# A change to a kernel

A Trainium2 kernel in raw Bass. Each change is traced through the code before it is run; then its result is given, and at the end why.

## The inputs

From the reference program:

~~~python
D_MODEL = 1024
BATCH = 1
SEQ = 256
DEPTH = 1
CHUNK = 64
N_META = 16
Q_BLOCK = 128
ROPE_THETA = 10000.0
NORM_EPS = 1e-6
NEG_INF = -1e30
FOX_HEADS = 8
FOX_HEAD_DIM = 64
DSA_HEADS = 8
Q_RANK = 256
KV_RANK = 128
QK_NOPE_DIM = 64
QK_ROPE_DIM = 32
V_HEAD_DIM = 64
IDX_HEADS = 4
IDX_HEAD_DIM = 64
IDX_ROPE_DIM = 32
IDX_TOPK_MAX = 256
N_EXPERTS = 32
TOP_K = 4
D_EXPERT = D_MODEL
SWIGLU_ALPHA = 1.702
SWIGLU_LIMIT = 7.0
EXPERT_BLOCK = 128
FOX_WIDTH = FOX_HEADS * FOX_HEAD_DIM
DSA_WIDTH = DSA_HEADS * V_HEAD_DIM
IN_SPLITS = (FOX_WIDTH, FOX_WIDTH, FOX_WIDTH, FOX_HEADS, Q_RANK, KV_RANK, QK_ROPE_DIM, IDX_HEAD_DIM, IDX_HEADS, D_MODEL, D_MODEL)
D_IN = sum(IN_SPLITS)
kernel_name = 'hybrid_fox_dsa_moe_meta_layer'
_drawn_inputs = setup_inputs
def setup_inputs(seed: int = 0) -> dict:
    key = jax.random.key(seed)
    ks = jax.random.split(key, 24)
    f32 = jnp.float32
    L = DEPTH
    def nrm(k, shape, scale):
        return jax.random.normal(k, shape, f32) * scale
    def gain(k, shape):
        return 1.0 + 0.02 * jax.random.normal(k, shape, f32)
    return {
        'x': nrm(ks[0], (BATCH, SEQ, D_MODEL), 1.0),
        'meta_tokens': nrm(ks[1], (N_META, D_MODEL), 1.0),
        'norm_mix_g': gain(ks[2], (L, D_MODEL)),
        'w_in': nrm(ks[3], (L, D_MODEL, D_IN), D_MODEL ** -0.5),
        'b_forget': nrm(ks[4], (L, FOX_HEADS), 0.1),
        'q_norm_g': gain(ks[5], (L, Q_RANK)),
        'w_uq': nrm(ks[6], (L, Q_RANK, DSA_HEADS * (QK_NOPE_DIM + QK_ROPE_DIM)), Q_RANK ** -0.5),
        'kv_norm_g': gain(ks[7], (L, KV_RANK)),
        'w_uk': nrm(ks[8], (L, DSA_HEADS, QK_NOPE_DIM, KV_RANK), KV_RANK ** -0.5),
        'w_uv': nrm(ks[9], (L, DSA_HEADS, KV_RANK, V_HEAD_DIM), KV_RANK ** -0.5),
        'w_qidx': nrm(ks[10], (L, Q_RANK, IDX_HEADS * IDX_HEAD_DIM), Q_RANK ** -0.5),
        'kidx_ln_g': gain(ks[11], (L, IDX_HEAD_DIM)),
        'kidx_ln_b': nrm(ks[12], (L, IDX_HEAD_DIM), 0.02),
        'w_branch_a': nrm(ks[13], (L, FOX_WIDTH, D_MODEL), FOX_WIDTH ** -0.5),
        'w_branch_b': nrm(ks[14], (L, DSA_WIDTH, D_MODEL), DSA_WIDTH ** -0.5),
        'w_out': nrm(ks[15], (L, D_MODEL, D_MODEL), D_MODEL ** -0.5),
        'norm_ffn_g': gain(ks[16], (L, D_MODEL)),
        'w_router': nrm(ks[17], (L, D_MODEL, N_EXPERTS), D_MODEL ** -0.5),
        'b_router': nrm(ks[18], (L, N_EXPERTS), 0.01),
        'w_gate_up': nrm(ks[19], (L, N_EXPERTS, D_MODEL, 2 * D_EXPERT), D_MODEL ** -0.5),
        'b_gate_up': nrm(ks[20], (L, N_EXPERTS, 2 * D_EXPERT), 0.01),
        'w_down': nrm(ks[21], (L, N_EXPERTS, D_EXPERT, D_MODEL), D_EXPERT ** -0.5),
        'b_down': nrm(ks[22], (L, N_EXPERTS, D_MODEL), 0.01),
        'norm_final_g': gain(ks[23], (D_MODEL,)),
    }
def setup_inputs(seed=0):
    import zlib
    import numpy as np
    out = dict(_drawn_inputs(seed))
    spreads = {}
    factors = {'kv_norm_g': 3.241, 'b_gate_up': 8.0, 'b_down': 8.0, 'norm_final_g': 2.904}
    for name, (base, spread) in spreads.items():
        noise = np.random.default_rng([zlib.crc32(name.encode()), seed]).standard_normal(out[name].shape)
        drawn = base * np.exp(spread * noise) if base else spread * noise
        out[name] = jnp.asarray(drawn.astype(out[name].dtype))
    for name, factor in factors.items():
        out[name] = (out[name] * factor).astype(out[name].dtype)
    return out
~~~

## The kernel

This version passes the check below. Parts that the changes do not touch are left out, as marked.

~~~python
import concourse.bass as bass
from concourse import mybir
from contextlib import ExitStack
P = 128
D = 1024
SEQ = 256
META = 16
KEYS = META + SEQ
CH = D // P
HEADS = 8
HD = 64
NOPE, ROPE = 64, 32
QK = NOPE + ROPE
QRANK, KVRANK = 256, 128
IH, ID = 4, 64
# ... lines 16 to 25 left out
C_QA, C_KA, C_VA, C_MID = 0, 512, 1024, 1536
MID = 8 + QRANK + KVRANK + ROPE + ID + IH
# ... lines 28 to 31 left out
TILES = [(P, META), (P, META + P), (META, 0)]
WIDTH = [META + P, META + 2 * P]
K_ID, K_LT, K_ONE, K_FM, K_CM, K_IOTA, K_COS, K_SIN = 0, 128, 256, 384, 656, 928, 992, 1040
K_THR = 1088
KCOLS = 1092
SLOT = 2048
NSLOT = 8
MIX_LOADS = 24
GU_ROWS = 4
DN_ROWS = 2 * GU_ROWS
EWIDTH = GU_ROWS * 2 * D
ESLOT = 2 * NSLOT * SLOT // EWIDTH
GU_LOADS = CH // GU_ROWS
EXPERT_LOADS = GU_LOADS + 1
PASS_LOADS = EXPERTS * EXPERT_LOADS
# ... lines 47 to 54 left out
PIECE = 512
KEPT_FROM = (1, 2)
KEPT_PIECES = [(GU_ROWS - j) * 2 * D // PIECE for j in KEPT_FROM]
KEPT_BASE = (KEPT_PIECES[1], 0)
# ... lines 59 to 62 left out
HALVES = TURN_LOADS - GU_LOADS
LOAD_TURNS = (PASS_LOADS - ESLOT - REFILL_END) // TURN_LOADS
KEPT_LOAD = [GU_LOADS + EXPERT_LOADS * (KEPT_EXPERT + 2 * u - 1) + 1 for u in range(UNROLL)]
BIAS_TURN = KEPT_TURN + 1
LAST_READ = [("mid", 2)] * 2 + [("ka", 1), ("ka", 3), ("qa", 1), ("qa", 3)] + [("va", 2)] * 2 \
    + [("gate", 2 * m + 1) for m in range(8)] + [("ba", 3)] * 2 + [("bb", 3)] * 2 \
    + [None] * 2 + [("out", 1, 1)] * 2
V_MIX, V_FFN, V_Q, V_KV, V_ROWS = 0, 8, 16, 18, 19
LATENT = 32
def mixer_jobs():
    jobs = ["vec"]
    jobs += [("xT", 0, 0), ("xT", 0, 1), ("mid", 0), ("xT", 1, 0), ("xT", 1, 1), ("mid", 1)]
    jobs += [("xT", 2, 0), ("mid", 2), "vec2"]
# ... lines 76 to 97 left out
    jobs += [("bb", m) for m in range(4)]
    jobs += [("out", 0, 0), ("out", 0, 1), ("out", 1, 0), ("out", 1, 1)]
    jobs += [("hT", 0, 0), ("hT", 0, 1), ("hT", 1, 0), ("hT", 1, 1)]
# ... lines 101 to 107 stand in the diff
          norm_mix_g, norm_ffn_g, q_norm_g, kv_norm_g, w_router, b_router, w_gu, b_gu, w_dn, b_dn,
          norm_final_g, consts, out):
    f32, i32 = mybir.dt.float32, mybir.dt.int32
# ... lines 111 to 115 left out
    with ctx:
        def sb(name, cols, dt=f32):
            return ctx.enter_context(nc.sbuf_tensor(name, [P, cols], dt))
        def sem(name):
            return ctx.enter_context(nc.semaphore(name))
        ring = sb("ring", NSLOT * SLOT)
        kst = sb("kst", KCOLS)
        h1 = sb("h1", 2 * D)
        vT = sb("vT", V_ROWS)
# ... lines 125 to 128 left out
        st = sb("st", 64)
# ... lines 130 to 136 left out
        at = [0]
# ... lines 138 to 146 left out
        mid = take(3 * MID).rearrange("p (t n) -> p t n", t=3)
# ... lines 148 to 163 left out
        vraw = take(P)
        klng = take(ID)
        klnb = take(ID)
        at[0] = tail = 15936
# ... lines 168 to 170 left out
        xr = kcat[:, 0:CH * SEQ].rearrange("p (c k) -> p c k", c=CH)
# ... lines 172 to 175 left out
        pr = take(3 * KEYS)
# ... lines 177 to 181 left out
        more = arena[:, tail:tail + NSLOT * SLOT]
# ... lines 183 to 187 left out
        gbS = gbS.rearrange("p (c k) -> p c k", c=CH)
        qcat = qcat.rearrange("p (h k) -> p h k", h=HEADS)
        kcat = kcat.rearrange("p (h k) -> p h k", h=HEADS)
        isc = isc.rearrange("p (t k) -> p t k", t=2)
        wrk = wrk.rearrange("p (t k) -> p t k", t=2)
        selb = selb.rearrange("p (t k) -> p t k", t=2)
        gain = pr[0:GU_LOADS, 0:GU_ROWS * P]
        pr = pr.rearrange("p (t k) -> p t k", t=3)
        sm = sm.rearrange("p (t k) -> p t k", t=3)
        rel = rel.rearrange("p (t k) -> p t k", t=3)
        pT = [pT[:, n * 384:(n + 1) * 384] for n in range(4)]
        prm = [late[:, 512 + n * P:512 + (n + 1) * P] for n in range(2)]
        pM = [late[0:META, 1024 * n:1024 * n + 2 * SEQ].rearrange("p (u k) -> p u k", u=2) for n in range(2)]
        logf = logf.rearrange("p (a n) -> p a n", a=4)
        at[0] = 0
# ... lines 203 to 230 left out
        gT = kst[0:EXPERTS, K_LT:K_LT + 2 * P]
        yr = kst[:, K_FM:K_FM + 512]
# ... lines 233 to 236 left out
        ident = kst[:, K_ID:K_ID + P]
        ltri = kst[:, K_LT:K_LT + P]
        ones = kst[:, K_ONE:K_ONE + P]
        fmask = kst[:, K_FM:K_FM + KEYS]
        cmask = kst[:, K_CM:K_CM + KEYS]
        iota = kst[:, K_IOTA:K_IOTA + CAP]
        thr = kst[:, K_THR:K_THR + SEQ // CAP]
        cos = kst[:, K_COS:K_COS + 48].rearrange("p (t n) -> p t n", t=3)
        sin = kst[:, K_SIN:K_SIN + 48].rearrange("p (t n) -> p t n", t=3)
        psum = ctx.enter_context(nc.psum_tensor("psum", [P, 8 * 512], f32))
        bank = [psum[:, n * 512:(n + 1) * 512] for n in range(8)]
# ... lines 248 to 254 stand in the diff
        s_kst = sem("constants_loaded")
        s_bias = sem("biases_loaded")
        s_mixw = sem("small_mixer_weights_loaded")
# ... lines 258 to 262 left out
        slot_loaded = [sem(f"slot{n}_loaded") for n in range(NSLOT)]
        wide_loaded = [sem(f"wide_slot{n}_loaded") for n in range(ESLOT)]
        wide_used = [sem(f"wide_slot{n}_used") for n in range(ESLOT)]
        part_loaded = [sem(f"first_parts_of_slot{n}_loaded") for n in range(len(REFILL_PARTS))]
# ... lines 267 to 273 left out
        filled = [sem(f"bank{n}_filled") for n in range(ROT)]
        emptied = [sem(f"bank{n}_emptied") for n in range(ROT)]
# ... lines 276 to 310 left out
        s_rp = sem("router_partial_sums_ready")
        s_rc = sem("router_partial_sums_in_sbuf")
# ... lines 313 to 320 stand in the diff
        s_mask = sem("router_mask_ready")
        s_np = sem("pass_count_ready")
# ... lines 323 to 358 left out
        def job_bank(name):
            return bank[JOB[name] % ROT]
# ... lines 361 to 364 left out
        def fill_end(last, name):
            last.then_inc(filled[JOB[name] % ROT], 1)
# ... lines 367 to 370 left out
        def wait_emptied(eng, name):
            eng.wait_ge(emptied[JOB[name] % ROT], JOB[name] // ROT + 1)
        def slot_done(eng, tb, o):
            idx = GU_LOADS + o
            eng.wait_ge(wide_used[idx % ESLOT], tb * (QUARTERS * TURN_USES) + QUARTERS * (idx // ESLOT + 1))
        def cols(first, n):
            return slice(first, first + n) if isinstance(first, int) else bass.ds(first, n)
        def strided(row, c, j):
# ... lines 379 to 384 stand in the diff
        w_in_v = w_in[0].rearrange("(c p) n -> p c n", p=P)
        def load(sp, n, dst, src):
            if n >= NSLOT:
                wait_filled(sp, LAST_READ[n - NSLOT])
            sp.dma_start(dst, src).then_inc(slot_loaded[n % NSLOT], 16)
        def in_cols(sp, n, col, width):
            load(sp, n, slot(n)[:, 0:CH * width].rearrange("p (c n) -> p c n", c=CH),
                 w_in_v[:, :, col:col + width])
        def in_rows(sp, n, w, row):
            load(sp, n, slot(n).rearrange("p (k n) -> p k n", k=2),
                 w[0, row:row + 2 * P, :].rearrange("(k p) n -> p k n", p=P))
        def vector_rows(eng, dram, row, rows, loaded):
            eng.dma_start(vraw[row:row + rows, :], dram.rearrange("a (c p) -> (a c) p", p=P)).then_inc(loaded, 16)
# ... lines 398 to 411 stand in the diff
                in_cols(sp, 4 + k, C_QA + 256 * k, 256)
            for k in range(2):
                in_cols(sp, 6 + k, C_VA + 256 * k, 256)
            for k in range(4):
                in_cols(sp, 8 + k, C_GA + 256 * k, 256)
            for k in range(4):
                in_cols(sp, 12 + k, C_GB + 256 * k, 256)
# ... lines 419 to 424 left out
            def gate_up_rows(e, part):
                r = part * GU_ROWS * P
                return w_gu[0, cols(e, 1), r:r + GU_ROWS * P, :].rearrange("e (p j) n -> p (e j n)", j=GU_ROWS)
            def down_rows(e):
                return w_dn[0, cols(e, 1), :, :].rearrange("e (p j) n -> p (e j n)", j=DN_ROWS)
            def rows_of(idx_less, e0):
                m, part = divmod(idx_less, EXPERT_LOADS)
                return gate_up_rows(e0 + m, part) if part < GU_LOADS else down_rows(e0 + m - 1)
# ... lines 433 to 437 left out
            def whole_load(idx, base, e0):
                slot_free(idx, base)
                sp.dma_start(eslot(idx), rows_of(idx - GU_LOADS, e0)).then_inc(wide_loaded[idx % ESLOT], 16)
            def first_refill(base, passes):
                for n, parts in enumerate(REFILL_PARTS):
                    idx, per = ESLOT + n, QUARTERS // parts
                    for q in range(per, QUARTERS + 1, per):
                        if n == 0 and q == 1:
                            dst, src = (a[:, 0:QWIDTH].rearrange("p (h n) -> p h n", h=2)
                                        for a in (eslot(idx), rows_of(idx - GU_LOADS, 1)))
# ... lines 448 to 453 left out
                        part_of(idx, rows_of(idx - GU_LOADS, 1), q - per, q,
# ... lines 455 to 457 left out
            def last_loads(base):
                for idx in range(REFILL_END + LOAD_TURNS * TURN_LOADS, PASS_LOADS):
# ... lines 460 to 462 left out
                    rows = rows_of(idx - GU_LOADS, 1) if left else down_rows(EXPERTS - 1)
# ... lines 464 to 476 left out
            def loops_of_loads(b, base, first, last):
                with sp.Fori(first, last) as j:
# ... lines 479 to 517 left out
            def kept_pieces(n0, n1, u):
                col = KEPT_FROM[u] * 2 * D + PIECE * (n0 - KEPT_BASE[u])
                sp.dma_start(arena[:, kept_at[n0]:kept_at[n0] + PIECE * (n1 - n0)],
                             gate_up_rows(KEPT_EXPERT + 2 * u, 1)[:, col:col + PIECE * (n1 - n0)]).then_inc(s_kept, 16)
# ... lines 522 to 559 left out
            for n, col in enumerate(OUT_COLS):
                sp.wait_ge(s_fin, n + 1)
                sp.dma_start(out[0, 0:P, col], fin[:, 0, col]).then_inc(s_out, 16)
            sp.wait_ge(s_out, 64)
        @block.gpsimd
        def _(pool):
            nc.gpsimd.memset(st[:], 1.0).then_inc(s_clear, 1)
            nc.gpsimd.memset(mid[:, 2, :], 0.0).then_inc(s_clear, 1)
            nc.gpsimd.memset(late[:, 512:512 + 2 * P], 0.0).then_inc(s_clear, 1)
            vector_rows(pool, q_norm_g, LATENT, 2, s_vec2)
            vector_rows(pool, kv_norm_g, LATENT + V_KV - V_Q, 1, s_vec2)
            pool.wait_ge(slot_loaded[1], 16)
            for dst, src in ((bfor, b_forget), (klng, kln_g), (klnb, kln_b), (brt, b_router)):
                pool.dma_start(dst[:], src.broadcast_to([P, dst.shape[1]])).then_inc(s_late, 16)
            pool.dma_start(kst[:, P:KCOLS], consts[:, P:KCOLS]).then_inc(s_kst, 16)
# ... lines 575 to 580 left out
            pool.dma_start(wr[:].rearrange("p (b n) -> p b n", b=GU_LOADS),
                           w_router[0].rearrange("(b p j) e -> p b (j e)", p=P, j=GU_ROWS)).then_inc(s_wr, 16)
            for t in range(2):
                for n in range(2):
                    wait_filled(pool, ("xT", t, n))
            pool.wait_ge(s_clear, 3)
            nc.gpsimd.memset(qaT[HD:HD + 1, :, :], 1.0).then_inc(s_clear, 1)
            wait_emptied(pool, "FT")
            for h in range(HEADS):
# ... lines 590 to 598 stand in the diff
                sc.wait_ge(s_x[t], 16)
                src = h1[:, t * D:(t + 1) * D] if t < 2 else xs[0:META, 2 * D:3 * D]
                sc.activation(qtok[0:rows, 0, :], src, ACT.Square, accum_out=st[0:rows, t:t + 1]).then_inc(s_ss, 1)
# ... lines 602 to 612 left out
            for t in range(2):
                sc.wait_ge(s_xri, t + 1)
                wait_filled(sc, ("mid", t))
                empty_end(sc.activation(mid[:, t, :], job_bank(("mid", t))[:, 0:MID], ACT.Copy,
                                        scale=st[:, 3 + t:4 + t]), ("mid", t))
            sc.wait_ge(s_clear, 2)
            strips_out(("mid", 2), mid, MID // 4)
# ... lines 620 to 626 left out
            for t in range(3):
                wait_emptied(sc, ("mid", t))
            for t in range(2):
                sc.activation(rel[:, 0, 0:QRANK], mid[:, t, M_CQ:M_CQ + QRANK], ACT.Square,
                              accum_out=st[:, 8 + t:9 + t]).then_inc(s_mss, 1)
                sc.wait_ge(s_mss, t + 1)
            for t in range(3):
                sc.activation(rel[:, 0, 0:KVRANK], mid[:, t, M_CKV:M_CKV + KVRANK], ACT.Square,
# ... lines 635 to 653 left out
            def index_relu(n):
                t, h = divmod(n, IH)
# ... lines 656 to 683 left out
            def output_tile(n):
                sc.wait_ge(s_pv, 2 * n + 2)
                dst = (oaT if n < 2 else obT)[:, 2 * (n % 2):2 * (n % 2) + 2, :]
                sc.activation(dst, bank[6 + n % 2].rearrange("p (c k) -> p c k", c=2), ACT.Copy).then_inc(s_on, 1)
# ... lines 688 to 731 left out
            def pick_out(x, home, dst=pickgT):
                sc.wait_ge(s_pgf, x + 1)
                sc.activation(dst[0:CAP, :], bank[home][0:CAP, 0:2 * P], ACT.Copy)
                sc.activation(dst[CAP:2 * CAP, :], bank[home][0:CAP, 0:2 * P], ACT.Copy).then_inc(s_pgt, 1)
            def down_out(tb, o, home):
                slot_done(sc, tb, o)
                sc.activation(yr, bank[home], ACT.Copy).then_inc(s_y, 1)
# ... lines 739 to 755 left out
            with sc.Fori(0, n_pass) as b:
# ... lines 757 to 770 left out
                sc.activation(gT, bank[1][0:EXPERTS, 0:2 * P], ACT.Copy).then_inc(s_gT, 1)
# ... lines 772 to 788 left out
            for n, col in enumerate(OUT_COLS):
                sc.activation(fin[:, 1, col], fin[:, 1, col], ACT.Copy, scale=st[:, 31:32]).then_inc(s_fin1, 1)
                sc.wait_ge(s_fin1, n + 1)
                sc.dma_start(out[0, P:2 * P, col], fin[:, 1, col]).then_inc(s_out, 16)
        @block.vector
        def _(dve):
            v = nc.vector
            chain = [0]
            def link(ins):
                chain[0] += 1
                ins.then_inc(s_dch, 1)
                dve.wait_ge(s_dch, chain[0])
            def scaled(dst, src, vec, cols):
                return v.tensor_tensor(dst, src, vec.unsqueeze(2).broadcast_to([P] + cols), ALU.mult)
            def rope4(dst1, dst2, x1, x2, c, s, tmp):
# ... lines 804 to 807 left out
                link(v.tensor_tensor(d_, x2, c, ALU.mult))
                v.tensor_tensor(dst1, a, b_, ALU.subtract)
                return v.tensor_tensor(dst2, c_, d_, ALU.add)
            def input_scale(t):
                rows = TILES[t][0]
# ... lines 813 to 819 left out
                link(ins)
                meta_rows = xs[0:rows, t * D:(t + 1) * D]
                v.tensor_scalar(meta_rows, meta_rows, st[0:rows, 3 + t:4 + t], None, ALU.mult).then_inc(s_xs, 1)
            def input_features(t):
                rows, col = TILES[t]
                for n in range(2 if t < 2 else 1):
                    name = ("xT", t, n)
# ... lines 827 to 829 left out
                    dst = xr[:, 4 * n:4 * n + cs, t * P:(t + 1) * P] if t < 2 else xnT[:, :, col:col + rows]
                    empty_end(scaled(dst, src,
                                     vT[:, V_MIX + 4 * n:V_MIX + 4 * n + cs], [cs, rows]), name)
            def scaled_features(t):
                rows, col = TILES[t]
                wait_emptied(dve, ("xT", t, 1))
                dve.wait_ge(s_rb, t + 1)
                v.tensor_tensor(xnT[:, :, col:col + rows], xr[:, :, t * P:(t + 1) * P],
                                bank[7 - t][:, 0:P].unsqueeze(1).broadcast_to([P, CH, P]), ALU.mult).then_inc(s_xn, 1)
# ... lines 839 to 846 stand in the diff
            for t in (1, 2):
                input_scale(t)
# ... lines 849 to 851 left out
            for t in range(3):
                wait_emptied(dve, ("mid", t))
            z = logf[:, 0, :].rearrange("p (t h) -> p t h", t=3)
# ... lines 855 to 860 stand in the diff
            kc = kk[:, :, 0:ID]
            link(v.tensor_reduce(st[:, 32:35], ki, AX.X, ALU.add))
            link(v.tensor_scalar(st[:, 32:35], st[:, 32:35], 1.0 / ID, None, ALU.mult))
            link(v.tensor_tensor(kc, ki, st[:, 32:35].unsqueeze(2).broadcast_to([P, 3, ID]), ALU.subtract))
            sqv = sq[:, 0:3 * ID].rearrange("p (t n) -> p t n", t=3)
            link(v.tensor_tensor(sqv, kc, kc, ALU.mult))
            link(v.tensor_reduce(st[:, 13:16], sqv, AX.X, ALU.add))
# ... lines 868 to 875 left out
            link(v.reciprocal(st[:, 8:16], st[:, 8:16]))
            for t in range(2):
                ins = v.tensor_scalar(mid[:, t, M_CQ:M_CQ + QRANK], mid[:, t, M_CQ:M_CQ + QRANK],
                                      st[:, 8 + t:9 + t], None, ALU.mult)
            ins.then_inc(s_cqn, 1)
            for t in range(3):
                ins = v.tensor_scalar(mid[:, t, M_CKV:M_CKV + KVRANK], mid[:, t, M_CKV:M_CKV + KVRANK],
                                      st[:, 10 + t:11 + t], None, ALU.mult)
            ins.then_inc(s_ckn, 1)
            link(v.tensor_tensor(kc, kc, st[:, 13:16].unsqueeze(2).broadcast_to([P, 3, ID]), ALU.mult))
            link(v.tensor_tensor(kc, kc, klng[:].unsqueeze(1).broadcast_to([P, 3, ID]), ALU.mult))
            link(v.tensor_tensor(kc, kc, klnb[:].unsqueeze(1).broadcast_to([P, 3, ID]), ALU.add))
            link(v.tensor_copy(kk[:, :, ID:ID + ROPE], mid[:, :, M_KR:M_KR + ROPE]))
            dve.wait_ge(s_kst, 16)
            dve.wait_ge(s_idn, 16)
            v.tensor_tensor(lte, ltri, ident, ALU.add).then_inc(s_lte, 1)
# ... lines 892 to 897 left out
            empty_end(scaled(cqT, job_bank(("cqT", 0))[:].rearrange("p (c k) -> p c k", c=2),
                             vT[:, V_Q:V_Q + 2], [2, SEQ]), ("cqT", 0))
            wait_filled(dve, ("ckvT", 0))
            empty_end(v.tensor_scalar(ckvT, job_bank(("ckvT", 0))[:, 0:KEYS], vT[:, V_KV:V_KV + 1], None,
# ... lines 902 to 924 left out
            for t in range(2):
                w = WIDTH[t]
                for h in range(IH):
# ... lines 928 to 930 left out
                    ins = v.scalar_tensor_tensor(isc[:, t, 0:w], rel[:, n % 3, 0:w],
                                                 mid[:, t, M_IW + h:M_IW + h + 1], base, ALU.mult, ALU.add)
# ... lines 933 to 950 left out
                    ins = v.tensor_tensor_reduce(out=sm[:, i % 3, 0:w], in0=job_bank(("S", i))[:, 0:w],
                                                 in1=mask, scale=-scale, scalar=3e38, op0=ALU.add,
                                                 op1=ALU.min, accum_out=st[:, 16 + i % 3:17 + i % 3])
# ... lines 954 to 997 left out
            def pick_tile(t, col):
                return v.tensor_tensor(pick[:, t, :].rearrange("p (e j) -> p e j", e=2),
                                       iota.unsqueeze(1).broadcast_to([P, 2, CAP]),
                                       rk3[:, t, col].unsqueeze(2).broadcast_to([P, 2, CAP]), ALU.is_equal)
            def pick_pair(col):
                pick_tile(0, col)
                return pick_tile(1, col)
            def gathered_first(n):
                dve.wait_ge(s_gath, n * 2 + 1)
                for k in range(2):
                    scaled(xg[:, 2 * k:2 * k + 2, :], bank[0][:, 256 * k:256 * (k + 1)].rearrange("p (c j) -> p c j", c=2),
                           vT[:, V_FFN + 2 * k:V_FFN + 2 * k + 2], [2, P]).then_inc(s_xg if k else s_xg0, 1)
            def gathered(n, first=0):
                for k in range(first, 2):
                    dve.wait_ge(s_gath, n * 2 + (k + 1))
                    scaled(xg[:, 4 * k:4 * k + 4, :], bank[k].rearrange("p (c j) -> p c j", c=4),
                           vT[:, V_FFN + 4 * k:V_FFN + 4 * k + 4], [4, P]).then_inc(s_xg, 1)
# ... lines 1015 to 1023 left out
            def features_out(t, n):
# ... lines 1025 to 1027 left out
                empty_end(scaled(hT[:, 4 * n:4 * n + 4, t * P:(t + 1) * P], src,
                                 vT[:, V_FFN + 4 * n:V_FFN + 4 * n + 4], [4, P]), name)
# ... lines 1030 to 1036 left out
            def partial_sums_out(t):
                dve.wait_ge(s_rp, t + 1)
                v.tensor_copy(parts[t], bank[7 - t][:, 256:256 + P]).then_inc(s_rc, 1)
            def choose(t):
                dve.wait_ge(s_rt, t + 1)
                link(v.scalar_tensor_tensor(lg[:, t, :], bank[7 - t][:, 0:EXPERTS], st[:, 22 + t:23 + t],
                                            brt[:], ALU.mult, ALU.add))
                link(v.max(st[:, 40:48], lg[:, t, :]))
                link(v.match_replace(wk[:, 32 * t:32 * t + 32], st[:, 36:44], lg[:, t, :], TAKEN))
# ... lines 1046 to 1049 left out
            def rank_tile(t):
                dve.wait_ge(s_rank, t + 1)
                v.scalar_tensor_tensor(rk3[:, t, 0:EXPERTS], bank[7][:, 64 + 32 * t:96 + 32 * t], RANK0,
                                       msk[:, 32 * t:32 * t + 32], ALU.add, ALU.mult).then_inc(s_rkt, 1)
                dve.wait_ge(s_rkt, t + 1)
# ... lines 1055 to 1062 stand in the diff
            add_projected(1, 0)
            features_out(0, 1)
            row_scale(0)
# ... lines 1066 to 1069 left out
            rank_tile(0)
            features_out(1, 1)
            row_scale(1)
# ... lines 1073 to 1079 stand in the diff
            v.tensor_copy(npi[:], st[:, 49:50]).then_inc(s_np, 1)
            dve.wait_ge(s_np, 1)
            n_pass = dve.value_load(npi[0:1, 0:1], min_val=1, max_val=SEQ // CAP)
# ... lines 1083 to 1095 left out
            def expert_steps(first):
                step = [0]
                def mlink(ins):
                    step[0] += 1
                    ins.then_inc(s_moe, 1)
                    dve.wait_ge(s_moe, first + step[0])
# ... lines 1102 to 1130 left out
            def add_rows(x):
                for t in range(2):
                    dve.wait_ge(s_sc, x * 2 + (t + 1))
                    half = h1[:, t * D:(t + 1) * D]
                    v.tensor_tensor(half, half, banks(4 + 2 * t, 6 + 2 * t), ALU.add).then_inc(s_acc[t], 1)
                for t in range(2):
                    dve.wait_ge(s_acc[t], x + 1)
            def add_last_rows(x, b):
                for t in range(2):
                    for n in range(2):
# ... lines 1141 to 1145 left out
                        ins = v.tensor_tensor(part, part, bank[4 + 2 * t + n], ALU.add)
# ... lines 1147 to 1168 left out
            with dve.Fori(0, n_pass) as b:
# ... lines 1170 to 1183 left out
                for t in range(2):
                    dve.wait_ge(s_bm, b * 2 + (t + 1))
                    half = h1[:, t * D:(t + 1) * D]
                    v.tensor_tensor(half, half, banks(4 + 2 * t, 6 + 2 * t), ALU.add).then_inc(s_ba[t], 1)
# ... lines 1188 to 1207 left out
            for col in OUT_COLS:
                v.scalar_tensor_tensor(fin[:, 0, col], h1[:, col], st[:, 30:31], gfin[:, col],
                                       ALU.mult, ALU.mult).then_inc(s_fin, 1)
        @block.tensor
        def _(pe):
            mm = nc.tensor.matmul
            tr = nc.tensor.transpose
            def loaded(n):
                pe.wait_ge(slot_loaded[n % NSLOT], 16 * (n // NSLOT + 1))
            def used(last, n):
                last.then_inc(wide_used[n % ESLOT], 1)
            def win(n, width=256):
# ... lines 1220 to 1234 stand in the diff
                    pe.wait_ge(s_x[t], 16)
                else:
                    pe.wait_ge(s_xs, 1)
                tokens = h1 if t < 2 else xs
                for n in range(2 if t < 2 else 1):
                    name = ("xT", t, n)
                    fill_begin(pe, name)
                    for c in range(4 if t < 2 else CH):
                        ins = tr(job_bank(name)[:, c * rows:(c + 1) * rows],
# ... lines 1244 to 1280 stand in the diff
                for c in range(chunks):
                    for j in range(4):
                        lhs = xnT[:, c, 0:META] if chunks > 1 else ckvT[:, 0:META]
                        ins = mm(job_bank(name)[32 * j:32 * j + META, 0:width], lhs, weight(j, c),
                                 start=c == 0, stop=c == chunks - 1)
# ... lines 1286 to 1295 stand in the diff
                fill_begin(pe, name)
                loaded(s)
                for c in range(CH):
                    ins = mm(job_bank(name)[:, 0:width], win(s)[:, c, k * P:(k + 1) * P],
                             xnT[:, c, cols:cols + width], start=c == 0, stop=c == CH - 1)
                fill_end(ins, name)
# ... lines 1302 to 1308 left out
            for c in range(2):
                for t in range(2):
                    ins = tr(job_bank(name)[:, c * SEQ + t * P:c * SEQ + (t + 1) * P],
                             mid[:, t, M_CQ + c * P:M_CQ + (c + 1) * P], ident)
            fill_end(ins, name)
# ... lines 1314 to 1316 left out
            for t, (rows, col) in enumerate(TILES):
                ins = tr(job_bank(name)[:, col:col + rows], mid[0:rows, t, M_CKV:M_CKV + KVRANK],
                         ident[0:rows, 0:rows])
            fill_end(ins, name)
# ... lines 1321 to 1325 left out
            for k in range(4):
                ins = tr(job_bank("ukT")[:, k * P:(k + 1) * P], wuk[:, k * P:(k + 1) * P], ident)
            fill_end(ins, "ukT")
# ... lines 1329 to 1331 left out
            for t, (rows, col) in enumerate(TILES):
                ins = tr(job_bank(name)[0:QK, col:col + rows], kk[0:rows, t, :], ident[0:rows, 0:rows])
            fill_end(ins, name)
# ... lines 1335 to 1339 left out
            for t, (rows, col) in ((2, TILES[2]), (0, TILES[0]), (1, TILES[1])):
# ... lines 1341 to 1345 left out
                for n, (a, b_) in enumerate(terms):
                    ins = mm(FT[0:HEADS, col:col + rows], a, b_, start=n == 0, stop=n == len(terms) - 1)
            fill_end(ins, "FT")
            wait_emptied(pe, ("cqT", 0))
            for t in range(2):
                for n in range(2):
                    name = ("q", t, n)
                    fill_begin(pe, name)
                    for c in range(2):
                        ins = mm(job_bank(name)[:], cqT[:, c, t * P:(t + 1) * P],
                                 wq[:, c, n * 512:(n + 1) * 512], start=c == 0, stop=c == 1)
                    fill_end(ins, name)
            def index_queries(t):
# ... lines 1359 to 1361 left out
                for k in range(IH // 2):
                    ins = tr(job_bank(name)[:, k * P:(k + 1) * P],
                             qtok[:, t, 768 + 2 * k * ID:768 + 2 * (k + 1) * ID], ident)
                fill_end(ins, name)
# ... lines 1366 to 1370 left out
            def index_dots(t):
                wait_emptied(pe, ("qiT", t))
                for h in range(IH):
                    name = ("dots", t, h)
                    fill_begin(pe, name)
                    half = slice(h % 2 * ID, (h % 2 + 1) * ID)
# ... lines 1377 to 1388 left out
            def fox_values(t):
                name = ("va", t)
                rows, col = TILES[t]
# ... lines 1392 to 1527 left out
            def route(t, n):
                wait_emptied(pe, ("hT", t, n))
                wrv = wr[:].rearrange("p (c e) -> p c e", c=CH)
                for g in range(4):
                    c = 4 * n + g
                    ins = mm(bank[7 - t][32 * g:32 * g + EXPERTS, 256:256 + P], wrv[:, c, :],
# ... lines 1534 to 1536 left out
            def route_sum(t):
                pe.wait_ge(s_fold, 1)
                pe.wait_ge(s_rc, t + 1)
                mm(bank[7 - t][:, 0:EXPERTS], parts[t], fold, start=True, stop=True).then_inc(s_rt, 1)
            def gather(k):
                for c in range(4):
                    for t in range(2):
                        ins = mm(bank[k][:, c * P:(c + 1) * P], hs[:, t, (4 * k + c) * P:(4 * k + c + 1) * P],
                                 pick[:, t, :], start=t == 0, stop=t == 1)
                ins.then_inc(s_gath, 1)
            def gather_first(t, k, c0=0, c1=4):
                for c in range(c0, c1):
                    ins = mm(bank[k][:, c * P:(c + 1) * P], hs[:, t, (4 * k + c) * P:(4 * k + c + 1) * P],
                             pick[:, t, :], start=t == 0 and c == 0, stop=t == 1 and c == 3)
                if t == 1 and c1 == 4:
# ... lines 1552 to 1570 left out
            def bias_features():
                for m in range(2 * CH):
                    h, c = divmod(m, CH)
                    part = slice(32 * (h + 1), 32 * (h + 1) + EXPERTS)
                    ins = tr(bank[h][:, c * EXPERTS:(c + 1) * EXPERTS], strided(braw[h], c, DN_ROWS),
                             ident[part, part])
# ... lines 1577 to 1580 left out
            rb = bank[7]
            mm(rb[:, 64:96], ltri, mk[0], start=True, stop=True)
            mm(rb[:, 96:128], ones, mk[0], start=True, stop=False).then_inc(s_rank, 1)
            def stay_warm(n):
                for _ in range(n):
                    mm(bank[1][:, 0:P], ident, ident, start=True, stop=True)
# ... lines 1587 to 1597 left out
            gather_first(0, 0, 2, 4)
            stay_warm(WARM_GAP)
            pe.wait_ge(s_mask, 2)
# ... lines 1601 to 1607 stand in the diff
            gather_first(1, 0)
            gather_first(0, 1, 2, 4)
            pe.wait_ge(s_np, 1)
# ... lines 1611 to 1613 left out
            def features(x, home):
                pe.wait_ge(s_gl, x + 1)
                for m in range(CH):
                    ins = tr(bank[home + m // 4][:, (m % 4) * P:(m % 4 + 1) * P], gl[:, m * P:(m + 1) * P], ident)
                ins.then_inc(s_tf, 1)
            def arrived(tb, o):
                idx = GU_LOADS + o
# ... lines 1621 to 1624 left out
            def first_half(o):
                left = PASS_LOADS - 1 - (TURNS - 1) * TURN_LOADS - GU_LOADS - o
                pe.wait_ge(half_loaded[left], ahead[0])
            def gate_up(tb, o, e, home, fresh, between, before_end, kept=None, ending=False,
                        first_pass_rows=None):
                for c in range(CH):
                    k, j = divmod(c, GU_ROWS)
# ... lines 1632 to 1638 left out
                    if j == (GU_ROWS // 2 if ending else 0):
                        arrived(tb, o + k)
                        if o + k == GU_LOADS - 1 and e == 1:
# ... lines 1642 to 1644 left out
                    idx = GU_LOADS + o + k
# ... lines 1646 to 1649 left out
                    for n in range(2):
                        for h in range(2):
# ... lines 1652 to 1655 left out
                            ins = mm(bank[home + n][h * CAP:(h + 1) * CAP, :], xg[:, c, e * CAP:(e + 1) * CAP],
# ... lines 1657 to 1664 left out
            def pick_rows(x, e, home=7):
                for t in range(2):
                    ins = tr(bank[home][0:CAP, t * P:(t + 1) * P], pickg[:, e, t, :], ident)
                ins.then_inc(s_pgf, 1)
            def down_chunk(c, w, first, last, home=1, rows=glu):
                for n in range(2):
                    ins = mm(bank[home][n * CAP:(n + 1) * CAP, :], rows[:, c * CAP:(c + 1) * CAP],
                             w[:, n * 512:(n + 1) * 512], start=first, stop=last)
# ... lines 1673 to 1740 left out
            def last_pair(tb, b):
# ... lines 1742 to 1744 left out
                first = PASS_LOADS - ESLOT
# ... lines 1746 to 1820 left out
def _constants(np):
# ... lines 1822 to 1830 left out
    half = ROPE // 2
    inv = (np.float32(10000.0) ** (-np.arange(half, dtype=np.float32) / np.float32(half))).astype(np.float32)
    for t, (rows, col) in enumerate(TILES):
# ... lines 1834 to 1837 left out
def kernel(**inputs):
# ... lines 1839 to 1844 left out
    for name in _INS:
        a = _np.ascontiguousarray(inputs[name])
        arrays[f"in_{name}"] = a
        aps[name] = nc.dram_tensor(f"in_{name}", a.shape, _mybir.dt.from_np(a.dtype), kind="ExternalInput").ap()
    consts = _constants(_np)
    arrays["consts"] = consts
    aps["consts"] = nc.dram_tensor("consts", consts.shape, _mybir.dt.float32, kind="ExternalInput").ap()
# ... lines 1852 to 1859 left out
~~~

## The check

Each version is built for the chip and then run in the instruction-level simulator with its race detector on. The run must end, and the outputs must be finite and agree with the reference within bounds. A version can fail by a data race, a semaphore race, a deadlock, NaN or inf, wrong values, a read of memory that it has not written, or a refusal by the build. The simulator fills memory that was never written with NaN and refuses most reads of bytes that still belong to an earlier tile.

## Change 1, to the kernel above

~~~diff
--- before.py
+++ after.py
@@ -101,7 +101,7 @@
     return jobs
 def attention_items():
     return [(b, t, 2 * pair + u) for b in range(2) for pair in range(HEADS // 2) for u in range(2) for t in range(2)]
-WARM_UP = 2
+WARM_UP = 3
 WARM_GAP = 2
 ROT = 6
 def build(nc, x, meta, w_in, b_forget, w_uq, w_uk, w_uv, w_qidx, kln_g, kln_b, w_a, w_b, w_out,
@@ -248,7 +248,8 @@
         def banks(a, b):
             return psum[:, a * 512:b * 512]
         s_x = [sem(f"x_tile{t}_loaded") for t in range(3)]
-        s_first = sem("first_half_of_first_weights_loaded")
+        s_pair = [sem(f"first_two_chunks_of_first_weights_in_slot{n}_loaded") for n in range(2)]
+        s_gain = sem("gain_of_experts_loaded")
         s_vec = sem("feature_vectors_loaded")
         s_vec2 = sem("latent_vectors_loaded")
         s_idn = sem("identity_loaded")
@@ -313,8 +314,6 @@
         s_fold = sem("four_identities_side_by_side_ready")
         s_rt = sem("router_products_ready")
         s_rank = sem("ranks_counted")
-        s_count = sem("rows_of_all_experts_counted")
-        s_top = sem("places_above_the_largest_logits_ready")
         s_rkt = sem("rank_table_ready")
         s_rmx = sem("router_maximum_ready")
         s_rex = sem("router_exp_ready")
@@ -379,6 +378,7 @@
             return row.rearrange("q (b p j) -> q b j p", p=P, j=j)[:, c // j, c % j, :]
         def slot(n):
             return ring[:, (n % NSLOT) * SLOT:(n % NSLOT + 1) * SLOT]
+        mid_w = [slot(n)[:, 0:CH // 2 * MID].rearrange("p (c n) -> p c n", c=CH // 2) for n in range(2)]
         def eslot(k):
             home, n = divmod(k % ESLOT, ESLOT // 2)
             return (ring if home else more)[:, n * EWIDTH:(n + 1) * EWIDTH]
@@ -398,14 +398,15 @@
         @block.sync
         def _(sp):
             sp.dma_start(h1[:, 0:D], x[0, 0:P, :]).then_inc(s_x[0], 16)
-            sp.dma_start(kst[:, 0:P], consts[:, 0:P]).then_inc(s_idn, 16)
-            first = slot(0)[:, 0:CH * (MID // 2)].rearrange("p (c n) -> p c n", c=CH)
-            half = CH // 2
-            sp.dma_start(first[:, 0:half, :], w_in_v[:, 0:half, C_MID:C_MID + MID // 2]).then_inc(s_first, 16)
+            def middle(n, c, loaded):
+                sp.dma_start(mid_w[n][:, c:c + 2, :],
+                             w_in_v[:, 4 * n + c:4 * n + c + 2, C_MID:C_MID + MID]).then_inc(loaded, 16)
+            middle(0, 0, s_pair[0])
+            middle(0, 2, slot_loaded[0])
             sp.dma_start(h1[:, D:2 * D], x[0, P:2 * P, :]).then_inc(s_x[1], 16)
-            sp.dma_start(first[:, half:CH, :], w_in_v[:, half:CH, C_MID:C_MID + MID // 2]).then_inc(slot_loaded[0], 16)
+            middle(1, 0, s_pair[1])
+            middle(1, 2, slot_loaded[1])
             sp.dma_start(xs[0:META, 2 * D:3 * D], meta).then_inc(s_x[2], 16)
-            in_cols(sp, 1, C_MID + MID // 2, MID // 2)
             for k in range(2):
                 in_cols(sp, 2 + k, C_KA + 256 * k, 256)
             for k in range(2):
@@ -590,9 +591,10 @@
                 pool.dma_start(kaT[HD:HD + 1, h, :], nF[h:h + 1, :]).then_inc(s_nf, 16)
         @block.scalar
         def _(sc):
+            sc.dma_start(kst[:, 0:P], consts[:, 0:P]).then_inc(s_idn, 16)
             vector_rows(sc, norm_mix_g, V_MIX, CH, s_vec)
             sc.dma_start(gain,
-                         norm_ffn_g.rearrange("a (c n) -> (a c) n", c=GU_LOADS)).then_inc(s_vec, 16)
+                         norm_ffn_g.rearrange("a (c n) -> (a c) n", c=GU_LOADS)).then_inc(s_gain, 16)
             sc.wait_ge(s_clear, 1)
             sc.activation(st[:, 60:61], st[:, 61:62], ACT.Sqrt)
             for t, (rows, _) in enumerate(TILES):
@@ -839,8 +841,6 @@
             dve.wait_ge(s_clear, 1)
             input_scale(0)
             wait_filled(dve, "vec")
-            v.tensor_copy(vT[:, V_FFN:V_Q].rearrange("p (b j) -> p b j", j=GU_ROWS),
-                          job_bank("vec")[:, V_FFN:V_Q].rearrange("p (j b) -> p b j", j=GU_ROWS))
             empty_end(v.tensor_copy(vT[:, 0:V_FFN], job_bank("vec")[:, 0:V_FFN]), "vec")
             wait_emptied(dve, "vec")
             input_features(0)
@@ -855,6 +855,8 @@
             v.tensor_tensor(z, mid[:, :, M_F:M_F + HEADS], bfor[:].unsqueeze(1).broadcast_to([P, 3, HEADS]),
                             ALU.add).then_inc(s_fz, 1)
             wait_filled(dve, "vec2")
+            v.tensor_copy(vT[:, V_FFN:V_Q].rearrange("p (b j) -> p b j", j=GU_ROWS),
+                          job_bank("vec2")[:, V_FFN:V_Q].rearrange("p (j b) -> p b j", j=GU_ROWS))
             empty_end(v.tensor_copy(vT[:, V_Q:V_ROWS], job_bank("vec2")[:, 0:V_ROWS - V_Q]), "vec2")
             wait_emptied(dve, "vec2")
             ki = mid[:, :, M_KI:M_KI + ID]
@@ -1055,8 +1057,7 @@
                 pick_tile(t, slice(0, 2)).then_inc(s_pick0, 1)
             v.tensor_reduce(fold, ident.rearrange("p (g e) -> p e g", g=P // EXPERTS), AX.X,
                             ALU.add).then_inc(s_fold, 1)
-            v.memset(st[:, 36:40], 3e38).then_inc(s_top, 1)
-            dve.wait_ge(s_top, 1)
+            link(v.memset(st[:, 36:40], 3e38))
             add_projected(0, 0)
             add_projected(0, 1)
             features_out(0, 0)
@@ -1073,7 +1074,7 @@
             partial_sums_out(1)
             choose(1)
             rank_tile(1)
-            dve.wait_ge(s_count, 1)
+            dve.wait_ge(s_rank, 3)
             link(v.tensor_reduce(st[:, 48:49], bank[6][:, 128:160], AX.X, ALU.max))
             link(v.tensor_tensor(st[:, 52:56], thr, st[:, 48:49].broadcast_to([P, SEQ // CAP]), ALU.is_lt))
             link(v.tensor_reduce(st[:, 49:50], st[:, 52:56], AX.X, ALU.add))
@@ -1220,15 +1221,10 @@
                 return slot(n)[:, 0:CH * width].rearrange("p (c n) -> p c n", c=CH)
             pe.wait_ge(s_clear, 2)
             for _ in range(WARM_UP):
-                mm(bank[7][:, 0:MID], mid[:, 2, 0:P], mid[:, 2, :], start=True, stop=True)
+                mm(bank[7][:, 0:MID // 2], mid[:, 2, 0:P], mid[:, 2, 0:MID // 2], start=True, stop=True)
             pe.wait_ge(s_idn, 16)
-            pe.wait_ge(s_vec, 32)
-            tr(job_bank("vec")[:, 0:V_FFN], vraw[0:V_FFN, :], ident[0:V_FFN, 0:V_FFN])
-            ffn = gain.rearrange("q (p j) -> q j p", j=GU_ROWS)
-            for j in range(GU_ROWS):
-                ins = tr(job_bank("vec")[:, V_FFN + j * GU_LOADS:V_FFN + (j + 1) * GU_LOADS], ffn[:, j, :],
-                         ident[0:GU_LOADS, 0:GU_LOADS])
-            fill_end(ins, "vec")
+            pe.wait_ge(s_vec, 16)
+            fill_end(tr(job_bank("vec")[:, 0:V_FFN], vraw[0:V_FFN, :], ident[0:V_FFN, 0:V_FFN]), "vec")
             def input_rows(t):
                 rows = TILES[t][0]
                 if t < 2:
@@ -1244,37 +1240,35 @@
                                  tokens[0:rows, t * D + (4 * n + c) * P:t * D + (4 * n + c + 1) * P],
                                  ident[0:rows, 0:rows])
                     fill_end(ins, name)
-            half = MID // 2
-            def mid_block(t, s, c0=0, c1=CH):
-                rows, col = TILES[t]
+            def mid_block(t, c0, c1):
                 name = ("mid", t)
-                if s == 0 and c0 == 0:
+                if c0 == 0:
                     fill_begin(pe, name)
-                    pe.wait_ge(s_first, 16)
                 for c in range(c0, c1):
-                    if c == CH // 2 or s == 1:
-                        loaded(s)
-                    if s == 0 and c % 4 == 0:
-                        wait_emptied(pe, ("xT", t, c // 4))
-                    ins = mm(job_bank(name)[:, s * half:(s + 1) * half], xr[:, c, t * P:(t + 1) * P],
-                             win(s, half)[:, c, :], start=c == 0, stop=c == CH - 1)
-                if s == 1 and c1 == CH:
+                    n, k = divmod(c, CH // 2)
+                    if k == 0:
+                        pe.wait_ge(s_pair[n], 16)
+                        wait_emptied(pe, ("xT", t, n))
+                    if k == 2:
+                        loaded(n)
+                    ins = mm(job_bank(name)[:, 0:MID], xr[:, c, t * P:(t + 1) * P], mid_w[n][:, k, :],
+                             start=c == 0, stop=c == CH - 1)
+                if c1 == CH:
                     fill_end(ins, name)
             def scale_along(t):
                 pe.wait_ge(s_xri, t + 1)
                 mm(bank[7 - t][:, 0:P], st[:, 3 + t:4 + t].broadcast_to([P, P]), ident, start=True,
                    stop=True).then_inc(s_rb, 1)
             input_rows(0)
-            mid_block(0, 0, 0, 4)
+            mid_block(0, 0, 4)
             input_rows(1)
-            mid_block(0, 0, 4, CH)
             scale_along(0)
-            mid_block(1, 0, 0, 6)
+            mid_block(1, 0, 3)
             scale_along(1)
             input_rows(2)
-            mid_block(1, 0, 6, CH)
-            mid_block(0, 1)
-            mid_block(1, 1)
+            mid_block(1, 3, 4)
+            mid_block(0, 4, CH)
+            mid_block(1, 4, CH)
             def meta_strips(name, width, weight):
                 fill_begin(pe, name)
                 chunks = CH if weight(0, 1) is not None else 1
@@ -1286,10 +1280,15 @@
                 fill_end(ins, name)
             q = MID // 4
             wait_emptied(pe, ("xT", 2, 0))
-            meta_strips(("mid", 2), q, lambda j, c: win(j // 2, half)[:, c, (j % 2) * q:(j % 2 + 1) * q])
+            meta_strips(("mid", 2), q, lambda j, c: mid_w[c // 4][:, c % 4, j * q:(j + 1) * q])
             n = V_ROWS - V_Q
             pe.wait_ge(s_vec2, 32)
+            pe.wait_ge(s_gain, 16)
             fill_begin(pe, "vec2")
+            ffn = gain.rearrange("q (p j) -> q j p", j=GU_ROWS)
+            for j in range(GU_ROWS):
+                tr(job_bank("vec2")[:, V_FFN + j * GU_LOADS:V_FFN + (j + 1) * GU_LOADS], ffn[:, j, :],
+                   ident[0:GU_LOADS, 0:GU_LOADS])
             fill_end(tr(job_bank("vec2")[:, 0:n], vraw[LATENT:LATENT + n, :],
                         ident[LATENT:LATENT + n, LATENT:LATENT + n]), "vec2")
             def feature_major(name, s, k, cols, width):
@@ -1601,7 +1600,7 @@
             mm(rb[:, 96:128], ltri, mk[1], start=False, stop=True).then_inc(s_rank, 1)
             for t in range(2):
                 ins = mm(bank[6][:, 128:160], ones, mk[t], start=t == 0, stop=t == 1)
-            ins.then_inc(s_count, 1)
+            ins.then_inc(s_rank, 1)
             gather_first(0, 1, 0, 2)
             pe.wait_ge(s_pick0, 2)
             pe.wait_ge(s_hs, 2)
~~~

### Trace

**Step 1. The hunks in order.**
- a. `WARM_UP` 2 → 3.
- b. `s_first` gives way to `s_pair[0..1]` and `s_gain`.
- c. `s_count` and `s_top` are removed.
- d. New view `mid_w[n]` on ring slots 0 and 1, shape [P, 4, MID].
- e. SP: the identity load leaves; four `middle` loads on `s_pair[n]` and `slot_loaded[n]` replace three loads.
- f. ACT: takes the identity load (`s_idn`); the `gain` load moves from `s_vec` to `s_gain`.
- g. DVE: the copy into `vT[:, V_FFN:V_Q]` moves from job "vec" to "vec2".
- h. DVE: the memset of `st[:, 36:40]` uses `link`.
- i. DVE: `s_count` ≥ 1 becomes `s_rank` ≥ 3.
- j. PE: narrower warm-up on bank 7; `s_vec` wait 32 → 16; "vec" holds one transpose.
- k. PE: `mid_block` accumulates all MID columns; new call order.
- l. PE: `meta_strips` reads `mid_w`; the `gain` transposes move into "vec2" behind `s_gain`.
- m. PE: the bank 6 count increments `s_rank`.

**Step 2. Sizes (a, b, c, d, j).** MID = 8+256+128+32+64+4 = 492. `mid_w[n]` spans 4·492 = 1968 ≤ SLOT = 2048. The mid matmul writes 492 fp32 columns, inside one 512-column bank. The warm-up writes `bank[7][:, 0:246]` from `mid[:, 2, :]`, zeroed by the second Pool memset and waited by `pe.wait_ge(s_clear, 2)`. Three semaphores come and three go.

**Step 3. Weight loads (e, k, l).** `middle(0,0)`: chunks 0,1 → `s_pair[0]`; `middle(0,2)`: chunks 2,3 → `slot_loaded[0]`; `middle(1,0)`: chunks 4,5 → `s_pair[1]`; `middle(1,2)`: chunks 6,7 → `slot_loaded[1]`. In `mid_block`, c=0 gives n=0,k=0 and waits `s_pair[0]`; c=2 runs `loaded(0)`; c=4 waits `s_pair[1]`; c=6 runs `loaded(1)`; c=7 reads `mid_w[1][:, 3, :]` = chunk 7. Each semaphore has one DMA in flight and is awaited at the full 16. Each `slot_loaded[n]` still gets one increment, so `16 * (n // NSLOT + 1)` holds for loads 8 and 9. Their reload waits `LAST_READ` = ("mid", 2), the last reader, `meta_strips`: j=3 takes columns 369:492 of chunk c, the same columns as before. All four waits precede it on PE.

**Step 4. Banks of the new order.** With ROT = 6 and the printed job list: vec→0, xT00→1, xT01→2, mid0→3, xT10→4, xT11→5, mid1→0, xT20→1, mid2→2, vec2→3. Do two open groups share a bank? mid0 (bank 3) and mid1 (bank 0) interleave with transposes into 4, 5, 1 and `scale_along` into 7 and 6. Each mid bank sees one `start=True`, at c=0, so no group's written-bits are cleared. `mid_block(1, 3, 4)` has k=3 and needs chunk 3, covered by the earlier `loaded(0)`; `xr` for t=1, n=0 was waited at c=0 of `mid_block(1, 0, 3)`.

**Step 5. Cycle check on that order.** `scale_along(0)` now comes before `mid_block(0, 4, CH)`; it waits `s_xri` ≥ 1, and `input_scale(0)` is the first DVE work, ahead of `wait_filled(dve, "vec")`. `scale_along(1)` needs `input_scale(1)`; of PE, DVE's printed steps up to there need the "vec" and xT fills and `s_rb` ≥ 1 at most, not a mid fill. ACT waits `wait_filled(sc, ("mid", t))` and releases banks 3 and 0, used by PE only at "vec2" and later. DVE lines 849–851 are left out. No printed cycle.

**Step 6. `s_vec`, `s_idn` (f, j).** `s_vec` now has one DMA; PE waits 16 before reading `vraw[0:8]`. The identity load keeps `s_idn` = 16 from ACT, a legal DMA issuer. `fill_end` sits on the single transpose.

**Step 7. The later read of `gain` (l).** `gain = pr[0:2, 0:512]`. PE now reads it at "vec2", after `s_gain` ≥ 16. Does anything overwrite `pr` earlier? No printed line writes `pr` before that point; the printed early scratch writes go to `rel` and `qtok`. Most of the arena layout (lines 168–181) and the writers of `pr` are left out. The read now lies closer to them, which stays an open risk not shown as a fault.

**Step 8. Bank 3 in "vec2" (g, l).** PE writes columns 8:10, 10:12, 12:14, 14:16, then 0:3 (n = 19−16). The ranges are disjoint. The Trainium skill, "PSUM — Partial Sum Buffer", states that a starting write clears bits and not data, and that matmuls complete in program order, so `fill_end` on the last transpose covers all five. `fill_begin(pe, "vec2")` precedes them and mid0 was emptied by ACT. DVE reads after `wait_filled(dve, "vec2")`; both copies are on DVE and `empty_end` sits on the second, the same strict FIFO queue. The rearrangement `(j b) → b j` matches column 8 + 2j + b. The first readers of `vT[:, V_FFN:…]` (`features_out`, `gathered`) come far behind `wait_emptied(dve, "vec2")`.

**Step 9. `link` on the memset (h).** `chain[0]` is a Python counter, so later links shift with it; `choose` and the step-i links are traced after. The line stands outside `dve.Fori`, and the loop body uses `mlink` on `s_moe`. The wait replaces the `s_top` wait one for one.

**Step 10. `s_rank` (i, m).** Increments, all on PE matmuls: first `mm(rb[:, 96:128], ones, mk[0], …)` → 1; `mm(rb[:, 96:128], ltri, mk[1], …)` → 2; the t=1 matmul into `bank[6][:, 128:160]` → 3. `rank_tile(0)` waits 1, `rank_tile(1)` waits 2, the new wait 3. One producer queue with in-order completion, so each value has one meaning and 3 is reached only by the count. The third increment needs no DVE work after `rank_tile(1)`; `pe.wait_ge(s_pick0, 2)` comes after it.

**Step 11. Changed timing around banks 7 and 6.** `scale_along(t)` writes `bank[7 - t][:, 0:P]`, DVE reads it behind `s_rb` ≥ t+1. The warm-up writes to bank 7 come earlier on PE. `xr` is written by DVE per (t, n) and read behind `wait_emptied(pe, ("xT", t, n))`, now at c=0 and c=4 of each tile. `xr` lives in `kcat`; its last read on PE, `mid_block(1, 4, CH)`, stays before `meta_strips`. Pool's `pool.wait_ge(slot_loaded[1], 16)` is still met by `middle(1, 2, …)`.

**Step 12. Weighing.** Loads, banks, accumulation flags and the three merged or split semaphores close on printed lines. The riskiest new access is PE's later read of `gain` inside `pr`: the load side is closed by `pe.wait_ge(s_gain, 16)`, and no printed line overwrites `pr` before "vec2" is filled. Second comes the copy out of bank 3, closed by `wait_filled(dve, "vec2")`. The forecast is that this version passes.

Verdict before the run: it passes the check (chance of passing: 77 in 100).

### Result

The version failed with a data race.

~~~text
PsumBankConflict: PSUM bank conflict (core 0): PE WRITE(psum) and the earlier PE WRITE(psum) both use PSUM bank 3, partitions 0-31, and nothing orders them: the earlier instruction is PE instruction #82 and engine PE is only synchronized with PE instructions through #42. PSUM collision: two Tensor Engine matmuls from different row tiles (stationary operands at SBUF partitions 0 and 32, tiling mode 32x128) write the same PSUM bank quadrant (partitions 0-127 and 0-127) without ordering. The PE array runs different row tiles of one tiling mode concurrently; on trn2 this is NRT error 1004 (PSUM_COLLISION) at 4 or more fp32 columns per matmul and silently wrong sums at 1-2 columns.
Prior Instruction I-2812 :  PE Matmult out=[dt.float32@psum_set+1550:[[4096, 128], [1, 2]]] in=[dt.float32@kst_set:[[1092, 2], [1, 2]], dt.float32@arena_set+29123:[[32352, 2], [4, 128]]] start_tensor_calc=True stop_tensor_calc=True is_transpose=True tile_size=(32, 128) tile_position=(0, 0) 
Current Instruction I-2813 :  PE Matmult out=[dt.float32@psum_set+1536:[[4096, 128], [1, 3]]] in=[dt.float32@kst_set+34976:[[1092, 3], [1, 3]], dt.float32@arena_set+1050548:[[32352, 3], [1, 128]]] start_tensor_calc=True stop_tensor_calc=True is_transpose=True tile_size=(32, 128) tile_position=(32, 0)  update:S[bank3_filled]++1
~~~

## Trying a fix

PE #82, the prior write I-2812, is the j=3 transpose of `gain`: 1550 = 3·512 + 14, bank 3 columns 14:16, operands from partition 0, position (0, 0). I-2813 is the `vraw` transpose: 1536 = column 0 of bank 3, identity offset 34976 = 32·1092 + 32, so partition 32 (`LATENT`) and position (32, 0). Disjoint columns do not help: both are 32-row tiles writing the same bank's quadrants, and no semaphore wait lies between them; PE is synchronized only through #42. The hunk that moved the `gain` transposes into "vec2" set this off; in "vec" both sources began at partition 0. A repair needs an ordering wait or one common row tile. Placing `gain` at partition 32 gives the latter without another semaphore. "vec" now has a single transpose, so it needs nothing.

~~~diff
--- before.py
+++ after.py
@@ -192,5 +192,5 @@
         wrk = wrk.rearrange("p (t k) -> p t k", t=2)
         selb = selb.rearrange("p (t k) -> p t k", t=2)
-        gain = pr[0:GU_LOADS, 0:GU_ROWS * P]
+        gain = pr[LATENT:LATENT + GU_LOADS, 0:GU_ROWS * P]
         pr = pr.rearrange("p (t k) -> p t k", t=3)
         sm = sm.rearrange("p (t k) -> p t k", t=3)
@@ -1289,5 +1289,5 @@
             for j in range(GU_ROWS):
                 tr(job_bank("vec2")[:, V_FFN + j * GU_LOADS:V_FFN + (j + 1) * GU_LOADS], ffn[:, j, :],
-                   ident[0:GU_LOADS, 0:GU_LOADS])
+                   ident[LATENT:LATENT + GU_LOADS, LATENT:LATENT + GU_LOADS])
             fill_end(tr(job_bank("vec2")[:, 0:n], vraw[LATENT:LATENT + n, :],
                         ident[LATENT:LATENT + n, LATENT:LATENT + n]), "vec2")
~~~

All five "vec2" transposes now read partitions from 32 and run at position (32, 0), where queue order suffices. The identity block there is still the 2 by 2 identity, and the output columns are unchanged. No semaphore or space is added. The remaining risk is a left-out use of `gain` or an early writer of partitions 32 and 33 in `pr`, or a second fault later in the change; both look unlikely. Chance of passing: 85 in 100.

The patched version passed the check.

The run confirms that one row tile for all five transposes removes the reported conflict and that the rest of the change passes the check; the patched version was not run on a chip. The patch cures the fault and gives up no part of the change. "A repair needs an ordering wait or one common row tile" is too narrow: writing the `gain` transposes into another, free bank would also separate the two row tiles.

## Why change 1 failed

The deciding rule is in the message and in the Trainium skill, "PSUM — Partial Sum Buffer": different row tiles may not access one bank at the same time, and software must synchronise them. Before the change the `gain` transposes shared job "vec" with `vraw[0:V_FFN, :]`, and the common start partition protected them. A chip would likely be harmed: the sources give wrong sums at one or two columns and error 1004 at four or more, and neither covers the three-column write.

The trace in hindsight. Step 8 rested on two statements that are true but not enough: "The ranges are disjoint" and "matmuls complete in program order, so `fill_end` on the last transpose covers all five". Completion order makes the single increment sound for DVE, but does not keep two writes from overlapping in time. The step never compared start partitions, though the diff prints `ident[0:GU_LOADS, 0:GU_LOADS]` just above `ident[LATENT:LATENT + n, LATENT:LATENT + n]`, and the page that the step cited warns of two TensorE writes from different row tiles into one bank quadrant.

Step 12 is false where it says that the banks "close on printed lines", and its forecast of a pass is wrong. It also ranked an overwrite of `gain` inside `pr` as the main risk; the patched version keeps `gain` in `pr`, on other partitions, and no run shows that fault. Step 2, "Three semaphores come and three go", and the columns 369:492 of step 3 hold.

To carry over. When a matmul or transpose moves into a PSUM bank that another TensorE instruction writes, compare the SBUF start partitions of their operands: different row tiles of one tiling mode writing one bank quadrant need a wait or an explicit drain, a common row tile or separate banks, even with disjoint columns.
